# Four PSUM banks for the norm transposes, and a shorter VectorE routing sequence before the expert loop

A Trainium2 kernel in raw Bass, reviewed for correctness before it was run.

## The reference

~~~python
import math
import jax, jax.numpy as jnp
from jax import lax
import numpy as np
D_MODEL = 1024
BATCH = 1
SEQ = 512
DEPTH = 2
CHUNK = 64
EPS = 1e-6
MASK_VALUE = -1e30
A_HEADS = 16
A_KV_HEADS = 2
A_GROUP = A_HEADS // A_KV_HEADS
A_HEAD_DIM = 64
A_WINDOW = 128
A_PREV_CHUNKS = A_WINDOW // CHUNK - 1
A_BAND = (A_PREV_CHUNKS + 1) * CHUNK
R_HEADS = 4
R_QK_DIM = 256
R_V_DIM = 256
R_ROPE_BASE = 10000.0
REL_BUCKETS = 32
REL_MAX_DIST = 128
N_GROUPS = 4
EXPERTS_PER_GROUP = 8
N_EXPERTS = N_GROUPS * EXPERTS_PER_GROUP
TOP_K = 2
D_EXPERT = 512
MOE_BLOCK = 128
IN_WIDTHS = (A_HEADS * A_HEAD_DIM, A_KV_HEADS * A_HEAD_DIM, A_KV_HEADS * A_HEAD_DIM,
             R_HEADS * R_QK_DIM, R_HEADS * R_QK_DIM, R_HEADS * R_V_DIM, R_HEADS * R_V_DIM,
             D_MODEL, D_MODEL)
IN_SPLITS = tuple(int(s) for s in np.cumsum(IN_WIDTHS)[:-1])
IN_TOTAL = int(sum(IN_WIDTHS))
kernel_name = "hybrid_swa_retention_hmoe_block"
def rms_norm(x, g):
    xf = x.astype(jnp.float32)
    y = xf * lax.rsqrt(jnp.mean(xf * xf, axis=-1, keepdims=True) + EPS)
    return (y * g.astype(jnp.float32)).astype(x.dtype)
def rel_bucket(rel):
    half = REL_BUCKETS // 2
    max_exact = half // 2
    offset = jnp.where(rel > 0, half, 0)
    n = jnp.abs(rel)
    nf = jnp.maximum(n, 1).astype(jnp.float32)
    large = max_exact + (jnp.log(nf / max_exact) / math.log(REL_MAX_DIST / max_exact)
                         * (half - max_exact)).astype(jnp.int32)
    large = jnp.minimum(large, half - 1)
    return offset + jnp.where(n < max_exact, n, large)
def rel_bias_band(table):
    n = jnp.arange(CHUNK)[:, None]
    m = jnp.arange(A_BAND)[None, :]
    buckets = rel_bucket(m - A_PREV_CHUNKS * CHUNK - n)
    return jnp.transpose(table[buckets], (2, 0, 1))
def band(xc):
    nc = xc.shape[1]
    xp = jnp.pad(xc, ((0, 0), (A_PREV_CHUNKS, 0), (0, 0), (0, 0), (0, 0)))
    return jnp.concatenate([xp[:, j:j + nc] for j in range(A_PREV_CHUNKS + 1)], axis=2)
def sliding_attention(q, k, v, q_gain, k_gain, sinks, bias):
    bsz, s = q.shape[0], q.shape[1]
    nc = s // CHUNK
    q = rms_norm(q, q_gain)
    k = rms_norm(k, k_gain)
    qc = q.reshape(bsz, nc, CHUNK, A_KV_HEADS, A_GROUP, A_HEAD_DIM)
    kb = band(k.reshape(bsz, nc, CHUNK, A_KV_HEADS, A_HEAD_DIM))
    vb = band(v.reshape(bsz, nc, CHUNK, A_KV_HEADS, A_HEAD_DIM))
    logits = jnp.einsum('bcqgrd,bckgd->bgrcqk', qc, kb,
                        preferred_element_type=jnp.float32) * (A_HEAD_DIM ** -0.5)
    logits = logits + bias.astype(jnp.float32).reshape(A_KV_HEADS, A_GROUP, CHUNK, A_BAND)[None, :, :, None]
    key_pos = jnp.arange(nc)[:, None] * CHUNK + jnp.arange(A_BAND)[None, :] - A_PREV_CHUNKS * CHUNK
    valid = (key_pos >= 0)[None, None, None, :, None, :]
    logits = jnp.where(valid, logits, MASK_VALUE)
    sink = sinks.astype(jnp.float32).reshape(A_KV_HEADS, A_GROUP)[None, :, :, None, None, None]
    mx = jnp.maximum(jnp.max(logits, axis=-1, keepdims=True), sink)
    p = jnp.exp(logits - mx)
    probs = p / (jnp.sum(p, axis=-1, keepdims=True) + jnp.exp(sink - mx))
    out = jnp.einsum('bgrcqk,bckgd->bcqgrd', probs.astype(v.dtype), vb)
    return out.reshape(bsz, s, A_HEADS * A_HEAD_DIM)
def rotary(x, pos):
    half = x.shape[-1] // 2
    inv = 1.0 / (R_ROPE_BASE ** jnp.linspace(0.0, 1.0, half, dtype=jnp.float32))
    ang = pos[:, None] * inv[None, :]
    cos = jnp.cos(ang)[None, :, None, :]
    sin = jnp.sin(ang)[None, :, None, :]
    x1, x2 = x[..., :half], x[..., half:]
    return jnp.concatenate([x1 * cos - x2 * sin, x1 * sin + x2 * cos], axis=-1)
def retention(q, k, v, g):
    bsz, s = q.shape[0], q.shape[1]
    nc = s // CHUNK
    dtype = v.dtype
    pos = jnp.arange(s, dtype=jnp.float32)
    q = rotary(q.astype(jnp.float32), pos)
    k = rotary(k.astype(jnp.float32), pos) * (R_QK_DIM ** -0.5)
    v = v.astype(jnp.float32)
    log_gamma = jnp.log(1.0 - 2.0 ** (-5.0 - jnp.arange(R_HEADS, dtype=jnp.float32)))
    n = jnp.arange(CHUNK, dtype=jnp.float32)
    inner_decay = jnp.exp(log_gamma[:, None, None] * jnp.abs(n[:, None] - n[None, :]))
    query_decay = jnp.exp(log_gamma[:, None] * (n + 1.0))
    key_decay = jnp.exp(log_gamma[:, None] * (CHUNK - 1.0 - n))
    chunk_decay = jnp.exp(log_gamma * CHUNK)
    def to_chunks(t):
        return jnp.transpose(t.reshape(bsz, nc, CHUNK, R_HEADS, t.shape[-1]), (1, 0, 3, 2, 4))
    def step(state, xs):
        qi, ki, vi = xs
        scores = jnp.einsum('bhnd,bhmd->bhnm', qi, ki) * inner_decay[None]
        out = (jnp.einsum('bhnm,bhme->bhne', scores, vi)
               + jnp.einsum('bhnd,bhde->bhne', qi, state) * query_decay[None, :, :, None])
        state = (state * chunk_decay[None, :, None, None]
                 + jnp.einsum('bhmd,bhme->bhde', ki * key_decay[None, :, :, None], vi))
        return state, out
    state0 = jnp.zeros((bsz, R_HEADS, R_QK_DIM, R_V_DIM), jnp.float32)
    _, oc = lax.scan(step, state0, (to_chunks(q), to_chunks(k), to_chunks(v)))
    o = jnp.transpose(oc, (1, 0, 3, 2, 4)).reshape(bsz, s, R_HEADS, R_V_DIM)
    o = o * lax.rsqrt(jnp.mean(o * o, axis=-1, keepdims=True) + EPS)
    o = o.reshape(bsz, s, R_HEADS * R_V_DIM) * jax.nn.silu(g.astype(jnp.float32))
    return o.astype(dtype)
def mixer_layer(x, norm_g, w_in, q_gain, k_gain, sinks, w_br_a, w_br_b, w_out, bias):
    bsz, s, _ = x.shape
    h = rms_norm(x, norm_g)
    proj = h @ w_in
    aq, ak, av, rq, rk, rv, rg, gate_a, gate_b = jnp.split(proj, IN_SPLITS, axis=-1)
    ya = sliding_attention(aq.reshape(bsz, s, A_HEADS, A_HEAD_DIM),
                           ak.reshape(bsz, s, A_KV_HEADS, A_HEAD_DIM),
                           av.reshape(bsz, s, A_KV_HEADS, A_HEAD_DIM),
                           q_gain, k_gain, sinks, bias) @ w_br_a
    yb = retention(rq.reshape(bsz, s, R_HEADS, R_QK_DIM),
                   rk.reshape(bsz, s, R_HEADS, R_QK_DIM),
                   rv.reshape(bsz, s, R_HEADS, R_V_DIM), rg) @ w_br_b
    merged = jax.nn.sigmoid(gate_a) * ya + jax.nn.sigmoid(gate_b) * yb
    return x + merged @ w_out
def hier_moe(x, norm_g, w_rg, w_re, w_gate, w_up, w_down):
    bsz, s, d = x.shape
    t = bsz * s
    h = rms_norm(x, norm_g).reshape(t, d)
    g_prob = jax.nn.softmax((h @ w_rg).astype(jnp.float32), axis=-1)
    g_idx = jnp.argmax(g_prob, axis=-1)
    g_w = jnp.max(g_prob, axis=-1, keepdims=True)
    e_logits = (h @ w_re).astype(jnp.float32).reshape(t, N_GROUPS, EXPERTS_PER_GROUP)
    e_logits = e_logits[jnp.arange(t), g_idx]
    e_w, e_idx = lax.top_k(jax.nn.softmax(e_logits, axis=-1), TOP_K)
    e_w = e_w / jnp.sum(e_w, axis=-1, keepdims=True)
    weights = g_w * e_w
    expert = g_idx[:, None] * EXPERTS_PER_GROUP + e_idx
    a = t * TOP_K
    flat_e = expert.reshape(a).astype(jnp.int32)
    flat_tok = jnp.arange(a, dtype=jnp.int32) // TOP_K
    flat_w = weights.reshape(a)
    order = jnp.argsort(flat_e)
    se = flat_e[order]
    counts = jnp.bincount(flat_e, length=N_EXPERTS)
    padded = ((counts + MOE_BLOCK - 1) // MOE_BLOCK) * MOE_BLOCK
    pend = jnp.cumsum(padded)
    pstart = pend - padded
    start = jnp.cumsum(counts) - counts
    dest = pstart[se] + jnp.arange(a, dtype=jnp.int32) - start[se]
    nb = (a + N_EXPERTS * (MOE_BLOCK - 1) + MOE_BLOCK - 1) // MOE_BLOCK
    buf = nb * MOE_BLOCK
    buf_tok = jnp.zeros((buf,), jnp.int32).at[dest].set(flat_tok[order])
    buf_w = jnp.zeros((buf,), jnp.float32).at[dest].set(flat_w[order])
    block_e = jnp.clip(jnp.searchsorted(pend, jnp.arange(nb) * MOE_BLOCK, side='right'), 0, N_EXPERTS - 1)
    xb = h[buf_tok].reshape(nb, MOE_BLOCK, d)
    def expert_block(args):
        xblk, e = args
        return (jax.nn.silu(xblk @ w_gate[e]) * (xblk @ w_up[e])) @ w_down[e]
    yb = lax.map(expert_block, (xb, block_e)).reshape(buf, d)
    y = jax.ops.segment_sum(yb.astype(jnp.float32) * buf_w[:, None], buf_tok, num_segments=t)
    return x + y.reshape(bsz, s, d).astype(x.dtype)
def setup_inputs(seed: int = 0) -> dict:
    key = jax.random.key(seed)
    ks = jax.random.split(key, 18)
    def nrm(k, shape, scale):
        return jax.random.normal(k, shape, jnp.float32) * scale
    a_w = A_HEADS * A_HEAD_DIM
    r_w = R_HEADS * R_V_DIM
    return {
        "x": nrm(ks[0], (BATCH, SEQ, D_MODEL), 1.0),
        "rel_bias": nrm(ks[1], (REL_BUCKETS, A_HEADS), 0.5),
        "mix_norm": 1.0 + nrm(ks[2], (DEPTH, D_MODEL), 0.02),
        "w_in": nrm(ks[3], (DEPTH, D_MODEL, IN_TOTAL), D_MODEL ** -0.5),
        "q_norm": 1.0 + nrm(ks[4], (DEPTH, A_HEAD_DIM), 0.02),
        "k_norm": 1.0 + nrm(ks[5], (DEPTH, A_HEAD_DIM), 0.02),
        "sinks": nrm(ks[6], (DEPTH, A_HEADS), 0.5),
        "w_branch_a": nrm(ks[7], (DEPTH, a_w, D_MODEL), a_w ** -0.5),
        "w_branch_b": nrm(ks[8], (DEPTH, r_w, D_MODEL), r_w ** -0.5),
        "w_out": nrm(ks[9], (DEPTH, D_MODEL, D_MODEL), D_MODEL ** -0.5),
        "ffn_norm": 1.0 + nrm(ks[10], (DEPTH, D_MODEL), 0.02),
        "w_router_group": nrm(ks[11], (DEPTH, D_MODEL, N_GROUPS), D_MODEL ** -0.5),
        "w_router_expert": nrm(ks[12], (DEPTH, D_MODEL, N_EXPERTS), D_MODEL ** -0.5),
        "w_gate": nrm(ks[13], (DEPTH, N_EXPERTS, D_MODEL, D_EXPERT), D_MODEL ** -0.5),
        "w_up": nrm(ks[14], (DEPTH, N_EXPERTS, D_MODEL, D_EXPERT), D_MODEL ** -0.5),
        "w_down": nrm(ks[15], (DEPTH, N_EXPERTS, D_EXPERT, D_MODEL), D_EXPERT ** -0.5),
    }
def reference(x, rel_bias, mix_norm, w_in, q_norm, k_norm, sinks, w_branch_a, w_branch_b,
              w_out, ffn_norm, w_router_group, w_router_expert, w_gate, w_up, w_down):
    bias = rel_bias_band(rel_bias)
    for l in range(DEPTH):
        x = mixer_layer(x, mix_norm[l], w_in[l], q_norm[l], k_norm[l], sinks[l],
                        w_branch_a[l], w_branch_b[l], w_out[l], bias)
        x = hier_moe(x, ffn_norm[l], w_router_group[l], w_router_expert[l],
                     w_gate[l], w_up[l], w_down[l])
    return x
_drawn_inputs = setup_inputs
def setup_inputs(seed=0):
    import zlib
    import numpy as np
    out = dict(_drawn_inputs(seed))
    spreads = {}
    factors = {'q_norm': 3.197, 'k_norm': 3.043, 'sinks': 37.024}
    for name, (base, spread) in spreads.items():
        noise = np.random.default_rng([zlib.crc32(name.encode()), seed]).standard_normal(out[name].shape)
        drawn = base * np.exp(spread * noise) if base else spread * noise
        out[name] = __import__('jax').numpy.asarray(drawn.astype(out[name].dtype))
    for name, factor in factors.items():
        out[name] = (out[name] * factor).astype(out[name].dtype)
    return out
~~~

## The kernel before

This version passed the check below.

Parts that the change does not touch are left out, as marked.

~~~python
from contextlib import ExitStack
import numpy as np
import concourse.bass as bass
from concourse import mybir
F32 = mybir.dt.float32
I32 = mybir.dt.int32
U32 = mybir.dt.uint32
F32R = mybir.dt.float32r
BF16 = mybir.dt.bfloat16
ALU = mybir.AluOpType
ACT = mybir.ActivationFunctionType
AX = mybir.AxisListType.X
P = 128
D = 1024
T = 512
DEPTH = 2
KD = D // P
NT = T // P
CHUNK = 64
BAND = 2 * CHUNK
HEADS, KV, HD = 16, 2, 64
RH, RD = 4, 256
BUCKETS = 32
NG, NE, F = 4, 32, 512
KF = F // P
BLK = 64
MAXBLK = NE + (2 * T - NE) // BLK + 1
EPS = 1e-6
BIG = 1e30
AQ, AK, AV, RQ, RK, RV, RG, GA, GB = 0, 1024, 1152, 1280, 2304, 3328, 4352, 5376, 6400
NREL = 192
CONSTS = [("ident", P), ("ones", P), ("upper", P), ("blk64", P), ("cos", T), ("sin", T),
          ("decay", RH * T), ("iota4", NT * NG), ("iota32", NE), ("group32", NE), ("iota64", BLK),
          ("upper64", NE)]
COFF = {}
# ... lines 36 to 39 left out
NCONST = _o
def shape_constants():
# ... lines 42 to 68 left out
    put("iota4", np.tile(np.arange(NG, dtype=np.float32) + 8, NT)[None, :].repeat(P, 0))
    put("iota32", np.arange(NE, dtype=np.float32)[None, :].repeat(P, 0))
    put("group32", (np.arange(NE) // (NE // NG)).astype(np.float32)[None, :].repeat(P, 0))
    put("iota64", np.arange(BLK, dtype=np.float32)[None, :].repeat(P, 0))
    j = np.arange(NE)
    put("upper64", (j[:, None] < j[None, :]).astype(np.float32) * BLK)
    return c, onehot
def tile_plan():
    plan = [("norm", i, None) for i in range(KD)]
    plan += [("ak", i, 0) for i in range(2)] + [("av", 2, 0)]
    plan += [("aq", 0, 1), ("vturn", 0, None), ("vturn", 1, None)] + [("aq", i, 1 + i // 4) for i in range(1, 8)]
    chunk = 3
    for g in range(2):
        for kind in ("rq", "rk", "rv", "rg"):
            plan += [(kind, 4 * g + i, chunk) for i in range(4)]
            chunk += 1
        plan += [("ga" if g == 0 else "bra", i, chunk + i // 4) for i in range(8)]
        chunk += 2
    for c in range(2):
        plan += [("gb", 4 * c + i, chunk) for i in range(4)]
        plan += [("brb", 4 * c + i, chunk + 1) for i in range(4)]
        chunk += 2
    plan += [("wo", i, chunk) for i in range(4)]
    for t in range(NT):
        plan += [("wo", 4 + t, chunk + 1)]
        if t >= 1:
            plan += [("norm2", 2 * (t - 1), None), ("norm2", 2 * (t - 1) + 1, None)]
    plan += [("norm2", 2 * (NT - 1), None), ("norm2", 2 * (NT - 1) + 1, None)]
    chunk += 2
    return plan, chunk
PLAN, NCH = tile_plan()
NTILE = len(PLAN)
assert NCH == 21
NB_PJ = 2
BANK_USES = [len(range(b, NTILE, NB_PJ)) for b in range(NB_PJ)]
QK_TILES = [n for n, (k, _, _) in enumerate(PLAN) if k in ("ak", "aq")]
MEAN_AT = {next(r for r in range(n + 1, NTILE) if PLAN[r][2] is not None): m
           for m, n in enumerate(QK_TILES)}
FIRST_R = max(MEAN_AT) + 1
UNITS = NT * HEADS // 2
RET_AT = {}
for _g, _k in enumerate(("ga", "bra")):
    _s = [n for n, (k, _, _) in enumerate(PLAN) if k == _k][0]
    for _i in range(8):
        RET_AT[_s + _i] = (2 * _g + _i // 4, _i % 4)
ST_OFF = [0, 512, 896, 1152]
RS_PARTS = [[0], [1], [2, 3]]
RV_CHUNKS = {c for k, _, c in PLAN if k == "rv"}
SPLIT = ("aq", "ak", "av", "rq", "rk", "rv", "rg", "ga", "gb")
def split_plan():
    tasks, last = [], [None] * 4
    for n, (kind, i, ch) in enumerate(PLAN):
        if kind not in SPLIT:
            continue
        if kind != "rv" or i % 4 == 0:
            for q in ([i % 4] if kind != "rv" else range(4)):
                at = n - 2 if last[q] is None else max(last[q], n - 2)
                end = at == n - 1 and last[q] == at and PLAN[at][0] == "rv"
                tasks.append((ch, q, n, at - end, end, last[q]))
        for q in ([i % 4] if kind != "rv" else range(4)):
            last[q] = n
    return tasks
TASKS = split_plan()
assert [t[3:5] for t in TASKS] == sorted(t[3:5] for t in TASKS)
SLOT_MIX = [10, 10, 0]
SLOT_USES = [s + NE // 2 for s in SLOT_MIX] + [NE // 2] * 3
def chunk_use(ch):
    return (ch + 1) // 2
DVE_LINKS = 294
CHUNK_END = [max(n for n, (_, _, c) in enumerate(PLAN) if c == i) + 1 for i in range(NCH)]
def mixer_chunk_source(i):
    cols = {1: AQ, 2: AQ + 512}
    order = {3: RQ, 4: RK, 5: RV, 6: RG, 7: GA, 8: GA + 512, 9: RQ + 512, 10: RK + 512, 11: RV + 512,
             12: RG + 512}
    cols.update(order)
    if i in cols:
        return "in", cols[i]
    return {13: ("bra", 0), 14: ("bra", 512), 15: ("in", GB), 16: ("brb", 0), 17: ("in", GB + 512),
            18: ("brb", 512), 19: ("out", 0), 20: ("out", 512)}[i]
def program(nc, x, rel_bias, mix_norm, w_in, q_norm, k_norm, sinks, w_branch_a, w_branch_b, w_out,
            ffn_norm, w_router_group, w_router_expert, w_gate, w_up, w_down, consts, onehot, out):
    ybuf = nc.dram_tensor("results_by_slot", (MAXBLK * BLK, D), F32, kind="Internal").ap()
    rel_dram = nc.dram_tensor("relative_bias", (HEADS, CHUNK, NREL), F32, kind="Internal").ap()
    ctx = ExitStack()
    with ctx:
        place = {}
        def sb(name, shape, dt=F32):
            place[name] = -(-nc.sbuf_base // 32) * 32
            return ctx.enter_context(nc.sbuf_tensor(name, shape, dt))
        def as_r(name, shape):
            return nc.alloc_sbuf_tensor_at(name + "_r", shape, F32R, offset=place[name])
        def sem(name):
            return ctx.enter_context(nc.semaphore(name))
        X = sb("X", [P, NT, D])
# ... lines 163 to 170 left out
        ST = sb("ST", [P, 1280])
# ... lines 172 to 179 left out
        S = sb("S", [P, 2, 2, BAND])
        PT = sb("PT", [P, 2, 2, BAND])
# ... lines 182 to 184 left out
        AA = sb("AA", [P, NT, NE], BF16)
# ... lines 186 to 189 left out
        bank = [ctx.enter_context(nc.psum_tensor(f"bank{i}", [P, 512], F32)) for i in range(8)]
# ... lines 191 to 194 left out
        def gathered(t, k):
            rows = (merged, hT)[t // 2][:, 4 * (t % 2) + 2 * k:4 * (t % 2) + 2 * k + 2, :]
            return rows.rearrange("p a t -> p (a t)")
        merged2 = rkv.rearrange("p (k t) -> p k t", t=T)
        X_r, hT_r, ring_r = as_r("X", [P, NT, D]), as_r("hT", [P, KD, T]), as_r("ring", [P, 3, 4096])
# ... lines 200 to 208 left out
        def split_part(c, q):
            w, w_r, hi = slots[c % 2], ring_r[:, c % 2, :], high_parts[q]
            if c in RV_CHUNKS:
                return w[:, 1024 * q:1024 * (q + 1)], w_r[:, 1024 * q:1024 * (q + 1)], hi
            w, w_r = (v.rearrange("p (k n) -> p k n", k=KD)[:, :, q * P:(q + 1) * P] for v in (w, w_r))
            return w, w_r, hi.rearrange("p (k n) -> p k n", k=KD)
        slot4 = [s.rearrange("p (k n) -> p k n", k=KF) for s in slots]
        sgb = rg
        gains = rg[:, :, :].rearrange("p (a b) t -> p a (b t)", a=2)
        xrow, yrow = hT[:, 0, :], hT[:, 1, :]
        xTe = hT[:, 2, :].rearrange("q (j h r) -> q j h r", j=4, h=2)
        act_s, act_g = hT[:, 3, 0:256], hT[:, 3, 256:512]
        act_T = hT[:, 4, 0:256].rearrange("q (j h r) -> q j h r", j=2, h=2)
        sel = PT[:, 0, :, :].rearrange("p a b -> p (a b)").rearrange("p (t s) -> p t s", t=NT)
        seq = [ST[:, 256 * k:256 * (k + 1)].rearrange("p (t s) -> p t s", t=NT) for k in range(2)]
        gate_up = [ring[:, 0:2, :], mix[:, 0:2, :]]
        ss, rstd, qg, kg, eps, sinkB = (small[:, 0:4], small[:, 4:8], small[:, 8:9], small[:, 9:10],
                                        small[:, 10:11], small[:, 12:28])
        mx, nm, es, rs, rden = (small[:, 32 + 4 * i:36 + 4 * i] for i in range(5))
        w12 = small[:, 56:64].rearrange("p (k t) -> p k t", k=2)
        gmax, gsum, gw, gidx, m1, m2, i1, i2, p2, dn = (small[:, 64 + 4 * i:68 + 4 * i] for i in range(10))
        destf = small[:, 104:112].rearrange("p (k t) -> p k t", k=2)
        ahead = small[:, 112:120].rearrange("p (k t) -> p k t", k=2)
        Lg = ST[:, 0:144].rearrange("p (t e) -> p t e", t=NT)
        gd = ST[:, 144:160].rearrange("p (t e) -> p t e", t=NT)
        gx = ST[:, 160:176].rearrange("p (t e) -> p t e", t=NT)
        me, tmp, A1, A2, base = (ST[:, 176 + 128 * i:304 + 128 * i].rearrange("p (t e) -> p t e", t=NT)
                                 for i in range(5))
        cntT = ST[0:NE, 944:1072]
        nbT = ST[0:NE, 1072:1200]
        const_in = sem("const_in")
        const2_in = sem("const2_in")
        x_in = [sem(f"x_in{t}") for t in range(NT)]
        x_kept = sem("x_kept")
# ... lines 243 to 257 left out
        full = sem("full")
        free = [sem(f"free{b}") for b in range(NB_PJ)]
        x_ready = sem("x_ready")
        ss_done = sem("ss_done")
# ... lines 262 to 319 left out
        def _(sp):
# ... lines 321 to 333 left out
            with sp.Fori(0, DEPTH) as l:
                sp.dma_start(gains[:, 0, :], mix_norm[bass.ds(l, 1), :].to_broadcast([P, D])).then_inc(gain_in, 16)
                for h in range(2):
                    sp.dma_start(qg[h * HD:(h + 1) * HD, :], q_norm[bass.ds(l, 1), :].rearrange("a d -> d a"))\
                        .then_inc(gain_in, 16)
                    sp.dma_start(kg[h * HD:(h + 1) * HD, :], k_norm[bass.ds(l, 1), :].rearrange("a d -> d a"))\
                        .then_inc(gain_in, 16)
                sp.dma_start(sinkB, sinks[bass.ds(l, 1), :].to_broadcast([P, HEADS])).then_inc(gain_in, 16)
                sp.wait_ge(u_full, sp.snap(before_last) + 1)
                for i in range(NCH):
                    s = i % 2
                    if i >= 2:
                        sp.wait_ge(full, l * NTILE + CHUNK_END[i - 2])
                    if i == NCH - 2:
                        sp.sem_inc(passed_sp, 1)
# ... lines 349 to 366 left out
                for e, w, ch in ((1, 0, NCH - 3), (1, 1, NCH - 3), (0, 1, NCH - 2), (0, 0, NCH - 1), (1, 2, NCH - 1)):
                    sp.wait_ge(full, l * NTILE + CHUNK_END[ch])
                    expert_weights(l, e, e, w)
                sp.wait_ge(routed, l + 1)
# ... lines 371 to 387 left out
        def _(pl):
# ... lines 389 to 394 left out
            pl.wait_ge(setup_vec, 1)
            pl.dma_start(rel_dram, small_rel(ST)[:, None, :].to_broadcast([HEADS, CHUNK, NREL])).then_inc(rel_out, 16)
            pl.wait_ge(w_arr[1], 16)
            pl.dma_start(cst[:, P:], consts[:, P:]).then_inc(const2_in, 16)
# ... lines 399 to 404 left out
            for i in range(MAXBLK * BLK // P):
                pl.dma_start(ybuf[i * P:(i + 1) * P, :], zero).then_inc(y_out if i == 0 else zero_out, 16)
            cnt = pl.alloc_register("pl_blocks")
            pl.reg_mov(cnt, 0)
            glob = pl.alloc_register("pl_row")
            with pl.Fori(0, DEPTH) as l:
# ... lines 411 to 414 left out
                for n, (kind, i, _) in enumerate(PLAN):
                    if kind in ("rq", "rk"):
                        n_raw += 1
                    if kind in ("rq", "rk") and i % 2 == 1:
# ... lines 419 to 421 left out
                        if pairs == 0:
                            pl.wait_ge(zero_out, 16 * (MAXBLK * BLK // P - 1))
                            pl.wait_ge(y_out, 16)
                        W(rraw, 16, n_raw)
                        pl.tensor_tensor(rot[:, 0, :], b, C("sin"), ALU.mult).then_inc(link_p, 1)
                        pl.tensor_tensor(rot[:, 1, :], a, C("sin"), ALU.mult).then_inc(link_p, 1)
                        W(link_p, 48, 6 * pairs + 2)
                        pl.tensor_tensor(a, a, C("cos"), ALU.mult).then_inc(link_p, 1)
                        pl.tensor_tensor(b, b, C("cos"), ALU.mult).then_inc(link_p, 1)
                        W(link_p, 48, 6 * pairs + 4)
                        pl.tensor_tensor(a, a, rot[:, 0, :], ALU.subtract).then_inc(link_p, 1)
                        pl.tensor_tensor(b, b, rot[:, 1, :], ALU.add).then_inc(link_p, 1)
                        W(link_p, 48, 6 * pairs + 6)
                        pairs += 1
# ... lines 436 to 439 left out
                pl.dma_start(wr[:, :, NG:NG + NE], w_router_expert[bass.ds(l, 1)].rearrange(
                    "a (k q) n -> q (a k) n", q=P)).then_inc(gain2_in, 16)
                pl.dma_start(gains[:, 1, :], ffn_norm[bass.ds(l, 1), :].to_broadcast([P, D])).then_inc(gain2_in, 16)
                pl.wait_ge(zero_out, 16 * (MAXBLK * BLK // P - 1))
                W(routed, 1, 1)
                pl.sem_inc(passed_pl, 1)
# ... lines 446 to 476 left out
        def _(pe):
# ... lines 478 to 486 left out
            with pe.Fori(0, DEPTH) as l:
# ... lines 488 to 490 left out
                outs = [0]
                def head_mean(count, get):
                    if norms[0] > 0:
                        W(n_root, 14, norms[0])
# ... lines 495 to 501 left out
                def logits(u):
# ... lines 503 to 516 left out
                    ins.then_inc(lg_full, 1)
                def turn(u):
                    W(pr_done, UNITS, u + 1)
                    if u >= 1:
# ... lines 521 to 566 left out
                def ret_step(h, k):
# ... lines 568 to 572 left out
                    elif k == 2:
                        ret_out(h, 0)
                        ret_out(h, 1)
                    else:
                        W(rsq, 8, 2 * h + 2)
                        head_mean(2, [(C("ones"), sq[:, e, :]) for e in range(2)])
                def router_logits(t):
                    W(hT_a, 12, 8 + t + 1)
                    W(hT_v, 12, 8 + t + 1)
                    if t == 0:
                        W(gain2_in, 48, 48)
                    for k in range(KD):
                        ins = pe.matmul(bank[4][:, t * 36:(t + 1) * 36], hT[:, k, t * P:(t + 1) * P], wr[:, k, :],
                                        start=(k == 0), stop=(k == KD - 1))
                    return ins
                bank_n = [0] * NB_PJ
                for n, (kind, i, ch) in enumerate(PLAN):
                    b = n % NB_PJ
                    ps = bank[b]
                    if kind == "norm2" and i % 2 == 0:
                        for t in {NT - 2: [0], NT - 1: list(range(1, NT - 1))}.get(i // 2, []):
                            router_logits(t)
                    W(free[b], BANK_USES[b], bank_n[b] + 1)
                    bank_n[b] += 1
                    if kind in ("norm", "norm2"):
                        t, half = i // 2, i % 2
                        W(hn_done, 2 * NT, NT * (kind == "norm2") + t + 1)
                        for k in range(4):
                            ins = pe.transpose(ps[:, k * P:(k + 1) * P], hn[:, t, (4 * half + k) * P:
                                                                            (4 * half + k + 1) * P], C("ident"))
# ... lines 603 to 612 left out
                    if kind in SPLIT and kind != "rv":
                        W(lo_done, len(TASKS), max(j for j, task in enumerate(TASKS) if task[2] <= n) + 1)
                    elif kind not in SPLIT and PLAN[n - 1][2] != ch:
                        W(w_arr[s], 16 * SLOT_USES[s], 16 * chunk_use(ch))
                    if kind == "ak" and i == 0:
                        W(hT_v, 12, 8)
                    src = None
                    if kind in ("bra", "brb"):
                        src = qTv if kind == "bra" else rqv
                        if kind == "bra":
                            W(at_done, UNITS, UNITS)
# ... lines 624 to 739 left out
        def _(ac):
            ac.dma_start(small[0:BUCKETS, 128:128 + HEADS], rel_bias).then_inc(const_in, 16)
            ac.dma_start(PT[0:BUCKETS, 0:1, :, :].rearrange("p a b c -> p (a b c)")[:, 0:NREL], onehot)\
                .then_inc(const_in, 16)
# ... lines 744 to 750 left out
            with ac.Fori(0, DEPTH) as l:
# ... lines 752 to 760 left out
                def root():
                    W(n_full, 14, roots[0] + 1)
                    if roots[0] > 0:
                        if roots[0] <= 10:
                            W(qk_done, 10, roots[0])
                        else:
                            W(ret_done, 8, 2 * (roots[0] - 10))
                    ac.activation(rr[:, :], bank[3][:, :], ACT.Sqrt, bias=eps, scale=1.0 if roots[0] < 10 else 1.0 / RD).then_inc(n_root, 1)
                    roots[0] += 1
                def split_high(n, end):
                    for j, (c, q, _, at, at_end, last) in enumerate(TASKS):
                        if (at, at_end) != (n, end):
                            continue
                        if c == 0:
                            W(kv_arr, 80, 80)
                        else:
                            W(w_arr[c % 2], 16 * SLOT_USES[c % 2], 16 * chunk_use(c))
                        if last is not None and PLAN[last][0] == "rv" and q < 3:
                            W(rv_read, 6, 3 * (PLAN[last][1] // 4) + q + 1)
                        elif last is not None:
                            W(full, NTILE, last + 1)
                        w, _, hi = split_part(c, q)
                        ac.activation(hi, w, ACT.Copy).then_inc(hi_done, 1)
                for t in range(NT):
                    W(x_ready, NT, t + 1)
                    squares(0, t)
                for n, (kind, i, ch) in enumerate(PLAN):
                    b = n % NB_PJ
                    ps = bank[b]
                    if kind == "wo" and i >= 4:
                        W(x_done, 8, i + 1)
                        squares(1, i - 4)
                    if kind == "norm":
                        W(full, NTILE, n + 1)
                        k0, t = 4 * (i % 2), i // 2
                        ac.activation(hT_r[:, k0:k0 + 4, t * P:(t + 1) * P],
                                      ps[:, :].rearrange("p (k t) -> p k t", t=P), ACT.Copy).then_inc(hT_a, 1)
                    if kind == "norm2" and i % 2 == 1:
                        W(full, NTILE, n + 1)
                        ac.activation(hT[:, 4:8, (i // 2) * P:(i // 2 + 1) * P],
                                      ps[:, :].rearrange("p (k t) -> p k t", t=P), ACT.Copy).then_inc(hT_a, 1)
                        W(hT_a, 12, 8 + i // 2 + 1)
                        ac.sem_inc(free[b], 1)
                    if kind in ("aq", "ak"):
                        W(full, NTILE, n + 1)
                        dst = qTv[:, i, :] if kind == "aq" else kT[:, i, CHUNK:CHUNK + T]
                        m = QK_TILES.index(n)
                        ac.activation(dst, ps[:, :], ACT.Copy)
# ... lines 809 to 813 left out
                    if kind == "av":
                        W(full, NTILE, n + 1)
                        ac.wait_ge(rel_out, 16)
                        ac.activation(v_T[:, CHUNK:], ps[:, :], ACT.Copy).then_inc(vT_done, 1)
                        W(vT_done, 2, 2)
                        ac.sem_inc(free[b], 1)
                    if kind in ("rq", "rk"):
                        W(full, NTILE, n + 1)
                        dst = rqv[:, i, :] if kind == "rq" else rk[:, i % 4, :]
                        m = [q for q in range(NTILE) if PLAN[q][0] in ("rq", "rk")].index(n)
                        ac.activation(dst, ps[:, :], ACT.Copy).then_inc(rraw, 1)
                        W(rraw, 16, m + 1)
# ... lines 826 to 892 left out
                W(rt_act, 4, 1)
                ac.activation(gx, gd, ACT.Exp).then_inc(rt_act, 1)
                W(rt_act, 4, 3)
                ac.activation(p2, dn, ACT.Exp).then_inc(rt_act, 1)
                W(routed, 1, 1)
                def take_rows():
# ... lines 899 to 915 left out
        def _(dv):
# ... lines 917 to 928 left out
            with dv.Fori(0, DEPTH) as l:
# ... lines 930 to 932 left out
                def link(ins):
                    n_link[0] += 1
                    ins.then_inc(link_v, 1)
                    dv.wait_ge(link_v, l * DVE_LINKS + n_link[0])
                def normalise(which, t):
                    W(sd_done, 2 * NT, NT * which + t + 1)
                    link(dv.reciprocal(rstd[:, t:t + 1], rstd[:, t:t + 1]))
                    if t == 0:
                        if which == 0:
                            W(gain_in, 96, 96)
                        else:
                            W(gain2_in, 48, 48)
                    dv.scalar_tensor_tensor(out=hn[:, t, :], in0=X[:, t, :], scalar=rstd[:, t:t + 1],
                                            in1=gains[:, which, :], op0=ALU.mult, op1=ALU.mult)\
                        .then_inc(hn_done, 1)
                    if which == 0 and t == 0:
                        link(dv.tensor_scalar(qg, qg, HD ** -0.5, None, ALU.mult))
                def evacuated(b, ins):
                    link(ins)
                    dv.sem_inc(free[b], 1)
                def qk_norm(m):
                    W(n_root, 14, m + 1)
                    link(dv.reciprocal(rr[:, :], rr[:, :]))
                    dst = kT[:, m, CHUNK:CHUNK + T] if m < 2 else qTv[:, m - 2, :]
                    dv.scalar_tensor_tensor(out=dst, in0=dst, scalar=kg if m < 2 else qg, in1=rr[:, :],
                                            op0=ALU.mult, op1=ALU.mult).then_inc(qk_done, 1)
                def split_low(n, end):
                    for j, (c, q, _, at, at_end, _) in enumerate(TASKS):
                        if (at, at_end) == (n, end):
                            W(hi_done, len(TASKS), j + 1)
                            w, w_r, hi = split_part(c, q)
                            dv.tensor_tensor(w_r, w, hi.bitcast(F32), ALU.subtract).then_inc(lo_done, 1)
                for n, (kind, i, ch) in enumerate(PLAN):
                    b = n % NB_PJ
                    ps = bank[b]
                    if kind == "norm2" and i % 2 == 0:
                        normalise(1, i // 2)
                    if kind == "norm" and i == 0:
                        normalise(0, 0)
                    if kind == "norm" and i % 2 == 0 and i // 2 + 1 < NT:
                        normalise(0, i // 2 + 1)
                    if kind == "norm":
                        k0, t = 4 * (i % 2), i // 2
                        if i % 2 == 0:
                            W(saved, NT, t + 1)
                        W(ss_done, 2 * NT, t + 1)
# ... lines 979 to 982 left out
                        dv.sem_inc(free[b], 1)
                    if kind == "norm2" and i % 2 == 0:
                        W(full, NTILE, n + 1)
                        dv.tensor_copy(hT[:, 0:4, (i // 2) * P:(i // 2 + 1) * P],
                                       ps[:, :].rearrange("p (k t) -> p k t", t=P)).then_inc(hT_v, 1)
# ... lines 988 to 997 left out
                    if kind == "bra":
                        W(full, NTILE, n + 1)
                        W(sga_done, 8, 8)
                        dv.tensor_tensor(merged[:, i, :], merged[:, i, :], ps[:, :], ALU.mult).then_inc(mg_done, 1)
                        W(mg_done, 16, i + 1)
                        dv.sem_inc(free[b], 1)
# ... lines 1004 to 1023 left out
                    if 0 <= u < UNITS:
# ... lines 1025 to 1042 left out
                        link(dv.tensor_tensor(mx[:, c2], mx[:, c2], sk, ALU.max))
                        link(dv.tensor_scalar(nm[:, c2], mx[:, c2], -1.0, None, ALU.mult))
                        dv.tensor_tensor(es[:, c2], sk, nm[:, c2], ALU.add).then_inc(mx_done, 1)
                        split_low(n, False)
                        W(ex_done, UNITS, u + 1)
                        link(dv.tensor_tensor(rden[:, c2], rs[:, c2], es[:, c2], ALU.add))
                        link(dv.reciprocal(rden[:, c2], rden[:, c2]))
                        for hh in range(2):
                            ins = dv.tensor_scalar(Su[:, hh, :], Su[:, hh, :], rden[:, 2 * q + hh:2 * q + hh + 1],
                                                   None, ALU.mult)
                        ins.then_inc(pr_done, 1)
                    else:
                        split_low(n, False)
                    split_low(n, True)
                    if n in RET_AT:
                        h, k = RET_AT[n]
                        o = COFF["decay"][0] + T * h
                        for part in {0: [0], 1: [1, 2]}.get(k, []):
                            W(rs_full, 12, 3 * h + part + 1)
                            if part == 0 and h > 0:
                                W(ro_full, 8, 2 * h)
                            for n_, mt in enumerate(RS_PARTS[part]):
                                w = T - P * mt
                                off = 0 if n_ == 0 else T - P * RS_PARTS[part][0]
                                ins = dv.tensor_tensor(ST[:, ST_OFF[mt]:ST_OFF[mt] + w],
                                                       bank[6 + part % 2][:, off:off + w], cst[:, o:o + w], ALU.mult)
                            ins.then_inc(st_done, 1)
                        if k == 3:
                            W(n_root, 14, 11 + h)
                            link(dv.reciprocal(rr[:, :], rr[:, :]))
                            W(rg_done, 8, 4 * (h // 2) + 4)
                            for e in range(2):
                                link(dv.tensor_tensor(rqv[:, 2 * h + e, :], bank[7 - e][:, :], rr[:, :], ALU.mult))
                                dv.tensor_tensor(rqv[:, 2 * h + e, :], rqv[:, 2 * h + e, :],
                                                 rg[:, 2 * (h % 2) + e, :], ALU.mult).then_inc(ret_done, 1)
                def bc(a, w):
                    return a[:, :, None].to_broadcast([P, NT, w])
                def first_best(dst_idx, vals, best, big, iota, w):
                    link(dv.tensor_tensor(tmp[:, :, 0:w], vals, bc(best, w), ALU.is_ge))
                    link(dv.scalar_tensor_tensor(out=tmp[:, :, 0:w], in0=tmp[:, :, 0:w], scalar=-big, in1=iota,
                                                 op0=ALU.mult, op1=ALU.add))
                    link(dv.tensor_reduce(dst_idx, tmp[:, :, 0:w], AX, ALU.min))
                i4 = C("iota4").rearrange("p (t e) -> p t e", t=NT)
                i32 = C("iota32")[:, None, :].to_broadcast([P, NT, NE])
                g32 = C("group32")[:, None, :].to_broadcast([P, NT, NE])
                W(rt_full, 3, 1)
                link(dv.tensor_copy(Lg, bank[4][:, 0:144].rearrange("p (t e) -> p t e", t=NT)))
                link(dv.tensor_reduce(gmax, Lg[:, :, 0:NG], AX, ALU.max))
                link(dv.tensor_tensor(gd, Lg[:, :, 0:NG], bc(gmax, NG), ALU.subtract))
                dv.sem_inc(rt_act, 1)
                first_best(gidx, Lg[:, :, 0:NG], gmax, 8.0, i4, NG)
                link(dv.tensor_scalar(gidx, gidx, 0.0, None, ALU.add))
                link(dv.tensor_tensor(tmp, g32, bc(gidx, NE), ALU.is_equal))
                link(dv.tensor_scalar(tmp, tmp, BIG, -BIG, ALU.mult, ALU.add))
                link(dv.tensor_tensor(me, Lg[:, :, NG:NG + NE], tmp, ALU.add))
                for k, (m, idx, A) in enumerate(((m1, i1, A1), (m2, i2, A2))):
                    link(dv.tensor_reduce(m, me, AX, ALU.max))
                    first_best(idx, me, m, 64.0, i32, NE)
                    link(dv.tensor_scalar(idx, idx, 64.0, None, ALU.add))
                    link(dv.tensor_tensor(A, i32, bc(idx, NE), ALU.is_equal))
                    if k == 0:
                        link(dv.scalar_tensor_tensor(out=me, in0=A, scalar=-2 * BIG, in1=me, op0=ALU.mult, op1=ALU.add))
                dv.tensor_tensor(AA[:, :, :], A1, A2, ALU.add).then_inc(rt_vec, 1)
                link(dv.tensor_tensor(dn, m2, m1, ALU.subtract))
                W(rt_act, 4, 2)
                dv.sem_inc(rt_act, 1)
                W(rt_full, 3, 2)
                link(dv.tensor_copy(cntT, bank[6][0:NE, 0:P]))
                link(dv.tensor_scalar(nbT, cntT, float(BLK), 1.0, ALU.is_gt, ALU.add))
                for k in range(2, T // BLK):
                    link(dv.scalar_tensor_tensor(out=nbT, in0=cntT, scalar=float(k * BLK), in1=nbT,
                                                 op0=ALU.is_gt, op1=ALU.add))
                dv.sem_inc(rt_vec, 1)
                link(dv.tensor_reduce(gsum, gx, AX, ALU.add))
                link(dv.reciprocal(gw, gsum))
                W(rt_act, 4, 4)
                link(dv.tensor_scalar(dn, p2, 1.0, None, ALU.add))
                link(dv.reciprocal(dn, dn))
                link(dv.tensor_tensor(w12[:, 0, :], gw, dn, ALU.mult))
                link(dv.tensor_tensor(w12[:, 1, :], w12[:, 0, :], p2, ALU.mult))
                W(rt_full, 3, 3)
                link(dv.tensor_copy(nblk[:, :], bank[3][0:1, 0:NE]))
                link(dv.tensor_copy(me[:, 0, :], bank[7][:, 0:NE]))
                link(dv.tensor_tensor(base, bank[5][:, 0:P].rearrange("p (t e) -> p t e", t=NT),
                                      me[:, 0:1, :].to_broadcast([P, NT, NE]), ALU.add))
                for k, A in enumerate((A1, A2)):
                    link(dv.tensor_tensor(tmp, A, base, ALU.mult))
                    link(dv.tensor_reduce(destf[:, k, :], tmp, AX, ALU.add))
                link(dv.tensor_copy(dest[:, :, :], destf))
                link(dv.tensor_copy(ahead, destf))
                dv.sem_inc(rt_vec, 1)
                dv.sem_inc(routed, 1)
                def select(q):
                    n = q + l
                    dv.wait_ge(row_full, q + 1)
                    for k in range(2):
                        dv.tensor_tensor(seq[k], C("iota64")[:, None, :].to_broadcast([P, NT, BLK]),
                                         ahead[:, k, :][:, :, None].to_broadcast([P, NT, BLK]), ALU.is_equal)\
                            .then_inc(sel_link, 1)
                    dv.wait_ge(sel_link, n * 3 + 2)
                    dv.tensor_tensor(sel, seq[0], seq[1], ALU.add).then_inc(sel_done, 1)
                    dv.tensor_scalar(ahead, ahead, -float(BLK), None, ALU.add).then_inc(sel_link, 1)
                    dv.wait_ge(sel_link, n * 3 + 3)
                    dv.sem_inc(passed_dv, 1)
                def take_turned():
                    q = dv.snap(prep)
                    dv.wait_ge(xt_full, q + 1)
                    dv.tensor_copy(hT[:, 2, :], bank[1][:, :]).then_inc(xt_done, 1)
                    dv.reg_add(prep, prep, 1)
                    select(dv.snap(prep))
                select(dv.snap(prep))
                take_turned()
                with dv.Fori(0, NE) as e:
                    nb = dv.value_load(nblk[0:1, bass.ds(e, 1)], min_val=1, max_val=8)
                    with dv.Fori(0, nb):
                        c = dv.snap(cnt)
                        dv.wait_ge(sg_done, c + 1)
                        dv.tensor_tensor(act_g, act_s, bank[2][:, 256:512], ALU.mult).then_inc(ac_done, 1)
                        dv.wait_ge(at_full, c + 1)
                        dv.tensor_copy(hT[:, 4, 0:256], bank[3][:, 0:256]).then_inc(aT_done, 1)
                        take_turned()
                        dv.reg_add(cnt, cnt, 1)
                for t in range(NT):
                    W(y_in[t], 32, 32)
                    for k in range(2):
                        dv.scalar_tensor_tensor(out=X[:, t, :], in0=gathered(t, k), scalar=w12[:, k, t:t + 1], in1=X[:, t, :],
                                                op0=ALU.mult, op1=ALU.add).then_inc(cmb, 1)
                        W(cmb, 2 * NT, 2 * t + k + 1)
                    dv.sem_inc(x_ready, 1)
                assert n_link[0] == DVE_LINKS, n_link[0]
def small_rel(ST):
    return ST[0:HEADS, 0:NREL]
_INS = ["x", "rel_bias", "mix_norm", "w_in", "q_norm", "k_norm", "sinks", "w_branch_a", "w_branch_b", "w_out",
        "ffn_norm", "w_router_group", "w_router_expert", "w_gate", "w_up", "w_down"]
def kernel(**inputs):
# ... lines 1178 to 1181 left out
    for name in _INS:
        a = np.ascontiguousarray(inputs[name])
        arrays[f"in_{name}"] = a
        args.append(nc.dram_tensor(f"in_{name}", a.shape, mybir.dt.from_np(a.dtype), kind="ExternalInput").ap())
    arrays["in_consts"], arrays["in_onehot"] = shape_constants()
    args.append(nc.dram_tensor("in_consts", (P, NCONST), F32, kind="ExternalInput").ap())
    args.append(nc.dram_tensor("in_onehot", (BUCKETS, NREL), F32, kind="ExternalInput").ap())
    args.append(nc.dram_tensor("out_x", (1, T, D), F32, kind="ExternalOutput").ap())
# ... lines 1190 to 1193 left out
~~~

## The change

The norm and norm2 transposes get PSUM banks of their own choosing through `bank_plan()`, so TensorE can run further ahead of the engines that evacuate them, while the other projection tiles keep alternating between banks 0 and 1. The routing chain on VectorE is shortened: the group mask is built in one fused step, the expert one-hots come straight from the shifted index in `tmp`, block counts are summed in a single column, and destinations are reduced directly into `ahead`. The gate weights `w12` are needed only when the expert results are combined, so their arithmetic moves behind the first `select`. This releases `routed` and the first row selection sooner.

~~~diff
--- before.py
+++ after.py
@@ -98,10 +98,17 @@
     return plan, chunk
 PLAN, NCH = tile_plan()
 NTILE = len(PLAN)
 assert NCH == 21
-NB_PJ = 2
-BANK_USES = [len(range(b, NTILE, NB_PJ)) for b in range(NB_PJ)]
+NB_PJ = 4
+def bank_plan():
+    banks, turn = [], 0
+    for kind, i, _ in PLAN:
+        banks.append({"norm": i % 4, "norm2": 2 + i % 2}.get(kind, turn))
+        turn ^= not kind.startswith("norm")
+    return banks
+BANK_OF = bank_plan()
+BANK_USES = [BANK_OF.count(b) for b in range(NB_PJ)]
 QK_TILES = [n for n, (k, _, _) in enumerate(PLAN) if k in ("ak", "aq")]
 MEAN_AT = {next(r for r in range(n + 1, NTILE) if PLAN[r][2] is not None): m
            for m, n in enumerate(QK_TILES)}
 FIRST_R = max(MEAN_AT) + 1
@@ -133,9 +140,9 @@
 SLOT_MIX = [10, 10, 0]
 SLOT_USES = [s + NE // 2 for s in SLOT_MIX] + [NE // 2] * 3
 def chunk_use(ch):
     return (ch + 1) // 2
-DVE_LINKS = 294
+DVE_LINKS = 289
 CHUNK_END = [max(n for n, (_, _, c) in enumerate(PLAN) if c == i) + 1 for i in range(NCH)]
 def mixer_chunk_source(i):
     cols = {1: AQ, 2: AQ + 512}
     order = {3: RQ, 4: RK, 5: RV, 6: RG, 7: GA, 8: GA + 512, 9: RQ + 512, 10: RK + 512, 11: RV + 512,
@@ -226,9 +233,9 @@
                                         small[:, 10:11], small[:, 12:28])
         mx, nm, es, rs, rden = (small[:, 32 + 4 * i:36 + 4 * i] for i in range(5))
         w12 = small[:, 56:64].rearrange("p (k t) -> p k t", k=2)
         gmax, gsum, gw, gidx, m1, m2, i1, i2, p2, dn = (small[:, 64 + 4 * i:68 + 4 * i] for i in range(10))
-        destf = small[:, 104:112].rearrange("p (k t) -> p k t", k=2)
+        nb_col = small[0:NE, 104:105]
         ahead = small[:, 112:120].rearrange("p (k t) -> p k t", k=2)
         Lg = ST[:, 0:144].rearrange("p (t e) -> p t e", t=NT)
         gd = ST[:, 144:160].rearrange("p (t e) -> p t e", t=NT)
         gx = ST[:, 160:176].rearrange("p (t e) -> p t e", t=NT)
@@ -586,9 +593,9 @@
                                         start=(k == 0), stop=(k == KD - 1))
                     return ins
                 bank_n = [0] * NB_PJ
                 for n, (kind, i, ch) in enumerate(PLAN):
-                    b = n % NB_PJ
+                    b = BANK_OF[n]
                     ps = bank[b]
                     if kind == "norm2" and i % 2 == 0:
                         for t in {NT - 2: [0], NT - 1: list(range(1, NT - 1))}.get(i // 2, []):
                             router_logits(t)
@@ -784,9 +791,9 @@
                 for t in range(NT):
                     W(x_ready, NT, t + 1)
                     squares(0, t)
                 for n, (kind, i, ch) in enumerate(PLAN):
-                    b = n % NB_PJ
+                    b = BANK_OF[n]
                     ps = bank[b]
                     if kind == "wo" and i >= 4:
                         W(x_done, 8, i + 1)
                         squares(1, i - 4)
@@ -962,9 +969,9 @@
                             W(hi_done, len(TASKS), j + 1)
                             w, w_r, hi = split_part(c, q)
                             dv.tensor_tensor(w_r, w, hi.bitcast(F32), ALU.subtract).then_inc(lo_done, 1)
                 for n, (kind, i, ch) in enumerate(PLAN):
-                    b = n % NB_PJ
+                    b = BANK_OF[n]
                     ps = bank[b]
                     if kind == "norm2" and i % 2 == 0:
                         normalise(1, i // 2)
                     if kind == "norm" and i == 0:
@@ -1076,13 +1083,13 @@
                                 dv.tensor_tensor(rqv[:, 2 * h + e, :], rqv[:, 2 * h + e, :],
                                                  rg[:, 2 * (h % 2) + e, :], ALU.mult).then_inc(ret_done, 1)
                 def bc(a, w):
                     return a[:, :, None].to_broadcast([P, NT, w])
-                def first_best(dst_idx, vals, best, big, iota, w):
+                def first_best(best_idx, vals, best, big, iota, w):
                     link(dv.tensor_tensor(tmp[:, :, 0:w], vals, bc(best, w), ALU.is_ge))
                     link(dv.scalar_tensor_tensor(out=tmp[:, :, 0:w], in0=tmp[:, :, 0:w], scalar=-big, in1=iota,
                                                  op0=ALU.mult, op1=ALU.add))
-                    link(dv.tensor_reduce(dst_idx, tmp[:, :, 0:w], AX, ALU.min))
+                    link(dv.tensor_reduce(best_idx, tmp[:, :, 0:w], AX, ALU.min))
                 i4 = C("iota4").rearrange("p (t e) -> p t e", t=NT)
                 i32 = C("iota32")[:, None, :].to_broadcast([P, NT, NE])
                 g32 = C("group32")[:, None, :].to_broadcast([P, NT, NE])
                 W(rt_full, 3, 1)
@@ -1090,47 +1097,40 @@
                 link(dv.tensor_reduce(gmax, Lg[:, :, 0:NG], AX, ALU.max))
                 link(dv.tensor_tensor(gd, Lg[:, :, 0:NG], bc(gmax, NG), ALU.subtract))
                 dv.sem_inc(rt_act, 1)
                 first_best(gidx, Lg[:, :, 0:NG], gmax, 8.0, i4, NG)
-                link(dv.tensor_scalar(gidx, gidx, 0.0, None, ALU.add))
-                link(dv.tensor_tensor(tmp, g32, bc(gidx, NE), ALU.is_equal))
-                link(dv.tensor_scalar(tmp, tmp, BIG, -BIG, ALU.mult, ALU.add))
-                link(dv.tensor_tensor(me, Lg[:, :, NG:NG + NE], tmp, ALU.add))
+                link(dv.tensor_tensor(tmp, g32, bc(gidx, NE), ALU.not_equal))
+                link(dv.scalar_tensor_tensor(out=me, in0=tmp, scalar=-BIG, in1=Lg[:, :, NG:NG + NE],
+                                             op0=ALU.mult, op1=ALU.add))
                 for k, (m, idx, A) in enumerate(((m1, i1, A1), (m2, i2, A2))):
                     link(dv.tensor_reduce(m, me, AX, ALU.max))
                     first_best(idx, me, m, 64.0, i32, NE)
-                    link(dv.tensor_scalar(idx, idx, 64.0, None, ALU.add))
-                    link(dv.tensor_tensor(A, i32, bc(idx, NE), ALU.is_equal))
+                    link(dv.tensor_tensor(A, tmp, bc(idx, NE), ALU.is_equal))
                     if k == 0:
                         link(dv.scalar_tensor_tensor(out=me, in0=A, scalar=-2 * BIG, in1=me, op0=ALU.mult, op1=ALU.add))
                 dv.tensor_tensor(AA[:, :, :], A1, A2, ALU.add).then_inc(rt_vec, 1)
                 link(dv.tensor_tensor(dn, m2, m1, ALU.subtract))
                 W(rt_act, 4, 2)
                 dv.sem_inc(rt_act, 1)
                 W(rt_full, 3, 2)
                 link(dv.tensor_copy(cntT, bank[6][0:NE, 0:P]))
-                link(dv.tensor_scalar(nbT, cntT, float(BLK), 1.0, ALU.is_gt, ALU.add))
+                link(dv.tensor_scalar(nb_col, cntT[:, 0:1], float(BLK), 1.0, ALU.is_gt, ALU.add))
                 for k in range(2, T // BLK):
-                    link(dv.scalar_tensor_tensor(out=nbT, in0=cntT, scalar=float(k * BLK), in1=nbT,
+                    last = k == T // BLK - 1
+                    link(dv.scalar_tensor_tensor(out=nbT if last else nb_col, in0=cntT if last else cntT[:, 0:1],
+                                                 scalar=float(k * BLK),
+                                                 in1=nb_col.to_broadcast([NE, P]) if last else nb_col,
                                                  op0=ALU.is_gt, op1=ALU.add))
                 dv.sem_inc(rt_vec, 1)
-                link(dv.tensor_reduce(gsum, gx, AX, ALU.add))
-                link(dv.reciprocal(gw, gsum))
-                W(rt_act, 4, 4)
-                link(dv.tensor_scalar(dn, p2, 1.0, None, ALU.add))
-                link(dv.reciprocal(dn, dn))
-                link(dv.tensor_tensor(w12[:, 0, :], gw, dn, ALU.mult))
-                link(dv.tensor_tensor(w12[:, 1, :], w12[:, 0, :], p2, ALU.mult))
                 W(rt_full, 3, 3)
                 link(dv.tensor_copy(nblk[:, :], bank[3][0:1, 0:NE]))
                 link(dv.tensor_copy(me[:, 0, :], bank[7][:, 0:NE]))
                 link(dv.tensor_tensor(base, bank[5][:, 0:P].rearrange("p (t e) -> p t e", t=NT),
                                       me[:, 0:1, :].to_broadcast([P, NT, NE]), ALU.add))
                 for k, A in enumerate((A1, A2)):
                     link(dv.tensor_tensor(tmp, A, base, ALU.mult))
-                    link(dv.tensor_reduce(destf[:, k, :], tmp, AX, ALU.add))
-                link(dv.tensor_copy(dest[:, :, :], destf))
-                link(dv.tensor_copy(ahead, destf))
+                    link(dv.tensor_reduce(ahead[:, k, :], tmp, AX, ALU.add))
+                link(dv.tensor_copy(dest[:, :, :], ahead))
                 dv.sem_inc(rt_vec, 1)
                 dv.sem_inc(routed, 1)
                 def select(q):
                     n = q + l
@@ -1150,8 +1150,15 @@
                     dv.tensor_copy(hT[:, 2, :], bank[1][:, :]).then_inc(xt_done, 1)
                     dv.reg_add(prep, prep, 1)
                     select(dv.snap(prep))
                 select(dv.snap(prep))
+                link(dv.tensor_reduce(gsum, gx, AX, ALU.add))
+                link(dv.reciprocal(gw, gsum))
+                W(rt_act, 4, 4)
+                link(dv.tensor_scalar(dn, p2, 1.0, None, ALU.add))
+                link(dv.reciprocal(dn, dn))
+                link(dv.tensor_tensor(w12[:, 0, :], gw, dn, ALU.mult))
+                link(dv.tensor_tensor(w12[:, 1, :], w12[:, 0, :], p2, ALU.mult))
                 take_turned()
                 with dv.Fori(0, NE) as e:
                     nb = dv.value_load(nblk[0:1, bass.ds(e, 1)], min_val=1, max_val=8)
                     with dv.Fori(0, nb):
~~~

## The check

The check is the build for the chip, then a run in the instruction-level simulator with its race detector on. The run must end, and the outputs must be finite and agree with the reference within bounds. The ways it can end:

A. it passes
B. a data race: two accesses to the same memory (SBUF, PSUM or DRAM) that nothing orders, a PSUM bank conflict among them
C. a semaphore race: a wait that different increments can meet, or an increment or clear that is not ordered with a wait and can change what the wait sees
D. deadlock or hang: instructions wait on each other for ever, whether the build finds the cycle, the simulator stops, or the run times out
E. NaN or inf turns up in an output or on the way
F. wrong values: finite, but they differ from the reference by more than the check allows
G. a read of memory that was never written or still holds another tile's data, or an access out of bounds
H. the build refuses the kernel: no space, an operand or instruction that the hardware rules do not allow, or a check of the builder such as low-precision accumulation
I. the chip stops the program with an error

## The review, before the run

**PSUM banks.** The order of non-norm tiles over banks 0 and 1 is unchanged, because eight norm tiles come first and norm2 tiles come in pairs. Bank 2 serves norm tiles 2 and 6 plus four norm2 tiles. Bank 3 serves norm tiles 3 and 7 plus four norm2 tiles. `BANK_USES` is therefore 6 for each, and PE, ACT and DVE all index `BANK_OF[n]`.

- The first `head_mean` writes bank 3 without an `n_root` wait. PE has already passed `W(hT_v, 12, 8)` at the first `ak`, so the norm evacuations are finished.
- The last attention and retention uses of banks 2 and 3 should be closed before norm2 by the `at_done` wait and the retention results that `brb` consumes.
- Router results reach bank 3 after `router_logits` has waited for `hT_a` and `hT_v` at 12.
- The next layer's norm tiles follow `hn_done`, which DVE raises after its last expert reads.
- The initial increments of `free[2]` and `free[3]` are in lines not shown. They need to follow `NB_PJ`, as the semaphore list does.

**Link count.** The `gidx` add goes (-1), the mask goes from three links to two (-1), two `idx` adds go (-2), and one copy goes (-1). That gives 294 - 5 = 289. The block-count chain still has seven links, and the moved block is outside the inner loops, so the assert holds.

**Routing algebra.**
- `iota4` carries +8, so `gidx` is already the group number. `not_equal` times `-BIG` masks the other groups.
- `tmp` holds `iota - 64` at a maximum, and `idx` is its minimum, so `is_equal` gives exactly one expert.
- `nb_col` uses column 104, freed by `destf`. It is written before it is read. It relies on equal columns in `cntT`, which counts multiplied by ones give.
- The last step, k = 7, widens the column to `nbT`.
- Writing `ahead` directly is safe: `dest` is copied under a link before `select` subtracts from `ahead`.

**Moved weights: the place that deserves the least trust.** `gx` is `ST[:, 160:176]`. The selection scratch is `seq = [ST[:, 256 * k:256 * (k + 1)]...]`, so `seq[0]` is `ST[:, 0:256]` and covers all of `gx`. `select` writes `seq[0]` with `ALU.is_equal`. The new order is `select(dv.snap(prep))`, then `link(dv.tensor_reduce(gsum, gx, AX, ALU.add))`. The exponentials are gone by then.

Columns 160 to 175 of `seq[0]` are token tile t = 2, slots 32 to 47. Each holds 1 only if that partition's first-choice destination in tile 2 is that slot of the first block. A partition can have at most one such 1, and it lands in one of the four `gsum` columns. An expert averages 32 assignments (1024 / 32), so slots 32 to 47 of expert 0 are thinly filled.

`gsum` is therefore 0 almost everywhere, and `dv.reciprocal(gw, gsum)` gives inf. Since `dn` is finite and positive, `w12[:, 0, :]` is inf and `w12[:, 1, :]` follows. The combine into `X` yields inf or NaN. Layer 1's norm then turns inf times 1/inf into NaN.

In the old order `gsum` was read before any `select`, so the shared scratch was harmless.

**Would a race be reported first?** ACT's write of `gx` is ordered before `select` by `W(rt_act, 4, 2)`. DVE's overwrite is waited on through `sel_link` before the reduce. All accesses are ordered and the bytes are written, so neither the race detector nor the uninitialised-memory check has a complaint. `p2` and `dn` live in `small` and survive; `W(rt_act, 4, 4)` moved with their use.

Chances: A 2%, B 4%, C 2%, D 3%, E 80%, F 6%, G 1%, H 2%, I 0%.

Forecast: E

## The result

The version produced NaN or inf.

~~~text
NonfiniteError: small has 512 nonfinite elements, 100%
~~~

## The repair

A later version passed the same check. Against the failing version:

~~~diff
--- before.py
+++ after.py
@@ -1105,18 +1105,20 @@
                     link(dv.tensor_reduce(m, me, AX, ALU.max))
                     first_best(idx, me, m, 64.0, i32, NE)
                     link(dv.tensor_tensor(A, tmp, bc(idx, NE), ALU.is_equal))
                     if k == 0:
                         link(dv.scalar_tensor_tensor(out=me, in0=A, scalar=-2 * BIG, in1=me, op0=ALU.mult, op1=ALU.add))
                 dv.tensor_tensor(AA[:, :, :], A1, A2, ALU.add).then_inc(rt_vec, 1)
                 link(dv.tensor_tensor(dn, m2, m1, ALU.subtract))
                 W(rt_act, 4, 2)
                 dv.sem_inc(rt_act, 1)
+                link(dv.tensor_reduce(gsum, gx, AX, ALU.add))
+                link(dv.reciprocal(gw, gsum))
                 W(rt_full, 3, 2)
                 link(dv.tensor_copy(cntT, bank[6][0:NE, 0:P]))
                 link(dv.tensor_scalar(nb_col, cntT[:, 0:1], float(BLK), 1.0, ALU.is_gt, ALU.add))
                 for k in range(2, T // BLK):
                     last = k == T // BLK - 1
                     link(dv.scalar_tensor_tensor(out=nbT if last else nb_col, in0=cntT if last else cntT[:, 0:1],
                                                  scalar=float(k * BLK),
                                                  in1=nb_col.to_broadcast([NE, P]) if last else nb_col,
                                                  op0=ALU.is_gt, op1=ALU.add))
@@ -1145,20 +1147,18 @@
                     dv.wait_ge(sel_link, n * 3 + 3)
                     dv.sem_inc(passed_dv, 1)
                 def take_turned():
                     q = dv.snap(prep)
                     dv.wait_ge(xt_full, q + 1)
                     dv.tensor_copy(hT[:, 2, :], bank[1][:, :]).then_inc(xt_done, 1)
                     dv.reg_add(prep, prep, 1)
                     select(dv.snap(prep))
                 select(dv.snap(prep))
-                link(dv.tensor_reduce(gsum, gx, AX, ALU.add))
-                link(dv.reciprocal(gw, gsum))
                 W(rt_act, 4, 4)
                 link(dv.tensor_scalar(dn, p2, 1.0, None, ALU.add))
                 link(dv.reciprocal(dn, dn))
                 link(dv.tensor_tensor(w12[:, 0, :], gw, dn, ALU.mult))
                 link(dv.tensor_tensor(w12[:, 1, :], w12[:, 0, :], p2, ALU.mult))
                 take_turned()
                 with dv.Fori(0, NE) as e:
                     nb = dv.value_load(nblk[0:1, bass.ds(e, 1)], min_val=1, max_val=8)
                     with dv.Fori(0, nb):
~~~

## Which parts matter

Each of these was run through the same check:

- only the part of the repair at lines 1114 to 1114 (from `W(rt_full, 3, 2)`) of the failing version: was refused by the build ("AssertionError: 291 /   line 1199, in kernel: program(nc, *args) /   line 922, in program: @block.vector")
- only the part of the repair at lines 1154 to 1155 (from `link(dv.tensor_reduce(gsum, gx, AX, ALU.add))`) of the failing version: was refused by the build ("AssertionError: 287 /   line 1195, in kernel: program(nc, *args) /   line 922, in program: @block.vector")

## Why

The fault is one of placement. The change moved the gate-weight arithmetic behind the first `select(dv.snap(prep))`, but part of the data it reads, `gx`, does not outlive that call.

`gx` is `ST[:, 160:176]`, where ScalarE leaves the group exponentials (`ac.activation(gx, gd, ACT.Exp)`). The selection scratch is `seq = [ST[:, 256 * k:256 * (k + 1)]...]`, so `seq[0]` is `ST[:, 0:256]` and contains all 16 columns of `gx`. The two names are views of one tensor. Nothing in the text of the moved lines shows the overlap.

The order on VectorE in the failing version is as follows.

1. `W(rt_act, 4, 2)` passes, so the exponentials are in `gx`.
2. The routing chain ends and `routed` is raised.
3. `select` writes `seq[0]` and `seq[1]` with `ALU.is_equal`, waits on `sel_link`, and builds `sel`.
4. `dv.tensor_reduce(gsum, gx, AX, ALU.add)` now sums four 0-or-1 flags per column in place of four exponentials.
5. `dv.reciprocal(gw, gsum)` divides by that sum.

With 64 slots per token tile, columns 160 to 175 of `seq[0]` are tile 2, slots 32 to 47. A flag there is 1 only if a token's first choice in tile 2 lands in one of those slots of the first block. If none does, every `gsum` is 0 and every `gw` is inf.

The message fits: "small has 512 nonfinite elements, 100%". `gw` lies in `small` and has 128 × 4 = 512 elements. `dn` and each half of `w12` have the same size, but `gw` is the first of them to be derived from the lost data.

The race detector had no ground to object. The write of `gx`, the overwrite and the late read are all ordered. The bytes read are written and finite; they are simply the wrong ones.

The repair moves two lines, the `gsum` reduction and the `gw` reciprocal, to just after `W(rt_act, 4, 2)` and its `dv.sem_inc(rt_act, 1)`. `gx` is complete there and no `select` of that layer has run. `gw` itself is `small[:, 72:76]`, outside the scratch and clear of `ahead` (`small[:, 112:120]`), which `select` also writes, so it survives until `w12` needs it. This is a cure: the true exponentials are summed.

The remaining moved lines, from `W(rt_act, 4, 4)` to the second `w12` product, stay behind `select` in the version that passed. They read `p2`, `dn`, `gw` and `w12`, all in `small` and clear of `ahead`. The bank plan, the masking, `nb_col` and `ahead` also stay as they were, so none of them caused the failure.

The runs of the two halves say nothing about the numerics. Adding the early lines without removing the late ones gives 291 links; removing without adding gives 287. Each trips the assertion on `DVE_LINKS`, which is 289. That count stopped both builds, but by the code the halves belong together for `gw` as well: removing the late lines alone would leave `gw` unwritten. Adding the early lines with the constant set to 291 was not run; by the code, the late pair would overwrite `gw` again.

The evidence does not name the instruction, nor the layer in which the check fired.

## On a chip

The fault would do harm on a chip as well: the same ordered overwrite destroys the group exponentials, so the gate weights come from selection flags. This rests on the code; what the chip's reciprocal returns for zero is not shown, but the weights would be wrong in any case.

## The review in hindsight

The review was right in letter and cause. What decided it was resolving both names to column ranges: "`seq[0]` is `ST[:, 0:256]` and covers all of `gx`", set against the new order of `select` and the `gsum` reduction. It then asked what the flags in columns 160 to 175 could be, and so chose nonfinite over finite wrong values. It also closed off a race report by naming the waits.

It followed the damage further than the run did. It described inf reaching `X` and NaN in the next layer's norm, while the check stopped at `small`, where `gw` lives. Its "almost everywhere" was cautious; the tool counted all 512.

Its count of 289 links was correct, as the run got past the build. Its bank reasoning on attention and retention was left at "should be closed": it named the `at_done` wait, which is printed, but the wait for the retention results is not among the printed lines; the repaired version kept the bank plan and passed.

## What to carry to other kernels

When a computation is moved later, resolve every operand to its buffer and column range, and compare it with everything written in between. Views of one scratch tensor under different names hide such overlaps. Semaphores and a race detector do not guard against this: an overwrite that is properly ordered before the read is no race. Moving only the part that reads the short-lived data back to before the overwrite, with its result in storage that survives, can keep most of the reordering.
